# A change to a kernel

A Trainium2 kernel in Tile. Each change is traced through the code before it is run; then its result is given, and at the end why.

## The inputs

From the reference program:

~~~python
D_MODEL = 1024
BATCH = 1
SEQ = 1024
DEPTH = 1
CHUNK = 64
EPS = 1e-6
GDN_HEADS = 4
GDN_DK = 128
GDN_DV = 128
GDN_CONV = 4
ATT_HEADS = 8
ATT_DH = 64
ATT_BAND = 9
REL_CLIP = 128
D_FF = 2816
FFN_CONV = 3
KEY_A = GDN_HEADS * GDN_DK
VAL_A = GDN_HEADS * GDN_DV
WIDTH_B = ATT_HEADS * ATT_DH
IN_SIZES = (KEY_A, KEY_A, VAL_A, VAL_A, GDN_HEADS, GDN_HEADS,
            WIDTH_B, WIDTH_B, WIDTH_B, D_MODEL, D_MODEL)
IN_SPLITS = tuple(sum(IN_SIZES[:i + 1]) for i in range(len(IN_SIZES) - 1))
D_IN = sum(IN_SIZES)
CONV_A = 2 * KEY_A + VAL_A
kernel_name = "hybrid_gdn_bandattn_convffn"
_drawn_inputs = setup_inputs
def setup_inputs(seed: int = 0) -> dict:
    key = jax.random.key(seed)
    ks = jax.random.split(key, 20)
    f32 = jnp.float32
    nrm = lambda k, shape, s: jax.random.normal(k, shape, f32) * s
    gain = lambda k, shape: 1.0 + 0.02 * jax.random.normal(k, shape, f32)
    dt = jnp.exp(jax.random.uniform(ks[4], (DEPTH, GDN_HEADS), f32, np.log(1e-3), np.log(1e-1)))
    return {
        "x": nrm(ks[0], (BATCH, SEQ, D_MODEL), 1.0),
        "norm_mix_w": gain(ks[1], (DEPTH, D_MODEL)),
        "w_in": nrm(ks[2], (DEPTH, D_MODEL, D_IN), D_MODEL ** -0.5),
        "conv_qkv_w": nrm(ks[3], (DEPTH, GDN_CONV, CONV_A), GDN_CONV ** -0.5),
        "a_log": jnp.log(jax.random.uniform(ks[5], (DEPTH, GDN_HEADS), f32, 1.0, 16.0)),
        "dt_bias": dt + jnp.log(-jnp.expm1(-dt)),
        "gdn_norm_w": gain(ks[6], (DEPTH, GDN_DV)),
        "w_branch_a": nrm(ks[7], (DEPTH, VAL_A, D_MODEL), VAL_A ** -0.5),
        "w_branch_b": nrm(ks[8], (DEPTH, WIDTH_B, D_MODEL), WIDTH_B ** -0.5),
        "rel_bias": nrm(ks[9], (DEPTH, ATT_HEADS, 2 * REL_CLIP + 1), 0.5),
        "w_out": nrm(ks[10], (DEPTH, D_MODEL, D_MODEL), D_MODEL ** -0.5),
        "norm_ffn_w": gain(ks[11], (DEPTH, D_MODEL)),
        "w_up": nrm(ks[12], (DEPTH, D_MODEL, 2 * D_FF), D_MODEL ** -0.5),
        "conv_ffn_w": nrm(ks[13], (DEPTH, FFN_CONV, 2 * D_FF), FFN_CONV ** -0.5),
        "conv_ffn_b": nrm(ks[14], (DEPTH, 2 * D_FF), 0.02),
        "w_down": nrm(ks[15], (DEPTH, D_FF, D_MODEL), D_FF ** -0.5),
        "norm_final_w": gain(ks[16], (D_MODEL,)),
    }
def setup_inputs(seed=0):
    import zlib
    import numpy as np
    out = dict(_drawn_inputs(seed))
    spreads = {}
    factors = {'norm_mix_w': 4.481,
     'gdn_norm_w': 7.719,
     'norm_ffn_w': 13.458,
     'conv_ffn_b': 13.927,
     'norm_final_w': 8.202,
     'rel_bias': 3.069}
    for name, (base, spread) in spreads.items():
        noise = np.random.default_rng([zlib.crc32(name.encode()), seed]).standard_normal(out[name].shape)
        drawn = base * np.exp(spread * noise) if base else spread * noise
        out[name] = __import__('jax').numpy.asarray(drawn.astype(out[name].dtype))
    for name, factor in factors.items():
        out[name] = (out[name] * factor).astype(out[name].dtype)
    return out
~~~

## The kernel

This version passes the check below. Parts that the changes do not touch are left out, as marked.

~~~python
import itertools
import concourse.bass as bass
import concourse.tile as tile
from concourse import bass_utils, mybir
from concourse._compat import with_exitstack
from contextlib import ExitStack
F32 = mybir.dt.float32
F32R = mybir.dt.float32r
AF = mybir.ActivationFunctionType
ALU = mybir.AluOpType
AX = mybir.AxisListType
PSUM = bass.MemoryType.PSUM
DRAM = bass.MemoryType.DRAM
P = 128
D = 1024
KT = D // P
T = 1024
NT = T // P
HN = 512
CH = 64
GH = 4
AH = 8
FF = 2816
FT = FF // P
EPS = 1e-6
NEG = -1.0e30
GFILL = (1, 3, 4, 1, 0)
AFILL = (0, 0, 0)
AHEAD = 2
LEAD = 1
PRI = 4000
BAND = 640
@with_exitstack
def hybrid_kernel(ctx: ExitStack, tc: tile.TileContext, a, dbg=None):
    nc = tc.nc
    mm = nc.tensor.matmul
    dbg = dbg or {}
    def dump(name, ap):
        if name in dbg:
            nc.sync.dma_start(dbg[name], ap)
    cst = ctx.enter_context(tc.tile_pool(name="cst", bufs=1))
    wst = ctx.enter_context(tc.tile_pool(name="wst", bufs=2))
    big = ctx.enter_context(tc.tile_pool(name="big", bufs=1))
    sml = ctx.enter_context(tc.tile_pool(name="sml", bufs=8))
    stg = ctx.enter_context(tc.tile_pool(name="stg", bufs=2))
    dp = ctx.enter_context(tc.tile_pool(name="dp", bufs=1, space=DRAM))
    BH = big.tile([P, KT, T], F32R, name="BH")
    BL = big.tile([P, KT, T], F32R, name="BL")
    ident = cst.tile([P, P], F32, name="ident")
    mhalf = cst.tile([P, 16], F32, name="mhalf")
    nc.vector.memset(mhalf, -0.5)
    ones = cst.tile([P, 1], F32, name="ones")
    nc.vector.memset(ones, 1.0)
    def rsqrt(out, in_):
        n = in_.shape[-1]
        nc.gpsimd.tensor_tensor(out=out, in0=in_, in1=mhalf[:, 0:n], op=ALU.pow)
    def split(src, hi, lo, eng=None):
        nc.scalar.copy(hi, src)
        (eng or nc.gpsimd).tensor_tensor(out=lo, in0=src, in1=hi.bitcast(F32), op=ALU.subtract)
    def load_w(src, eng=None):
        nk = src.shape[1]
        raw = wst.tile([P, nk, P], F32, tag="raw", name="wraw")
        nc.sync.dma_start(raw, src)
        hi = wst.tile([P, nk, P], F32R, tag="hi", name="whi")
        lo = wst.tile([P, nk, P], F32R, tag="lo", name="wlo")
        split(raw, hi, lo, eng)
        return hi, lo
    def proj_into(ps, w, xh, xl, nk, e):
        wh, wl = w
        s = slice(e * HN, (e + 1) * HN)
        for k in range(nk):
            mm(ps[:, s], wh[:, k, :], xh[:, k, s], start=k == 0, stop=False)
            mm(ps[:, s], wh[:, k, :], xl[:, k, s], start=False, stop=False)
            mm(ps[:, s], wl[:, k, :], xh[:, k, s], start=False, stop=k == nk - 1)
    def proj(pool, w, xh, xl, nk):
        wh, wl = w
        ps = pool.tile([P, T], F32, tag="mm", name="psproj")
        for k in range(nk):
            for w_, x_, st, sp in ((wh, xh, k == 0, False), (wh, xl, False, False), (wl, xh, False, k == nk - 1)):
                for e in range(2):
                    s = slice(e * HN, (e + 1) * HN)
                    mm(ps[:, s], w_[:, k, :], x_[:, k, s], start=st, stop=sp)
        return ps
    def proj_half(w, xh, xl, nk, e, ps=None):
        wh, wl = w
        if ps is None:
            ps = psP.tile([P, HN], F32, tag="p", name="psph")
        s = slice(e * HN, (e + 1) * HN)
        for k in range(nk):
            mm(ps, wh[:, k, :], xh[:, k, s], start=k == 0, stop=False)
            mm(ps, wh[:, k, :], xl[:, k, s], start=False, stop=False)
            mm(ps, wl[:, k, :], xh[:, k, s], start=False, stop=k == nk - 1)
        return ps, s
    def norm_tile(t, xt, wb, pool, psum, tag):
        junk = pool.tile([P, D], F32, tag="nh", name="junk")
        ssq = sml.tile([P, 1], F32, tag="ssq", name="ssq")
        nc.scalar.activation(junk, xt, AF.Square, accum_out=ssq)
        ms = sml.tile([P, 1], F32, tag="ms", name="ms")
        nc.vector.tensor_scalar(out=ms, in0=ssq, scalar1=1.0 / D, scalar2=EPS, op0=ALU.mult, op1=ALU.add)
        rs = sml.tile([P, 1], F32, tag="rs", name="rs")
        rsqrt(rs, ms)
        ht = pool.tile([P, D], F32, tag="nh", name="ht")
        nc.vector.scalar_tensor_tensor(out=ht, in0=xt, scalar=rs, in1=wb, op0=ALU.mult, op1=ALU.mult)
        s = slice(t * P, (t + 1) * P)
        for e in range(2):
            ps = psum.tile([P, HN], F32, tag=tag, name="pst")
            for i in range(4):
                k = 4 * e + i
                nc.tensor.transpose(out=ps[:, i * P:(i + 1) * P], in_=ht[:, k * P:(k + 1) * P], identity=ident)
            pv = ps.rearrange("p (k t) -> p k t", t=P)
            ks = slice(4 * e, 4 * e + 4)
            nc.scalar.copy(BH[:, ks, s], pv)
            nc.vector.tensor_tensor(out=BL[:, ks, s], in0=pv, in1=BH.bitcast(F32)[:, ks, s], op=ALU.subtract)
    psx = ExitStack()
    psP = psx.enter_context(tc.tile_pool(name="psP", bufs=2, space=PSUM))
    psy = ExitStack()
    psa = psy.enter_context(tc.tile_pool(name="psa", bufs=3, space=PSUM))
    psc = psy.enter_context(tc.tile_pool(name="psc", bufs=3, space=PSUM))
    dO = dp.tile([GH, P, T], F32, name="dO")
    dG = dp.tile([2 * KT, P, T], F32, name="dG")
    def gate_steps(n):
        for _ in range(n):
            i = next(gates, None)
            if i is not None:
                yield from gate(i)
    def gate(i):
        w = load_w(a["w_tiles"][4 * GH + 12 + i])
        gt = stg.tile([P, T], F32, tag="gt", name="gt")
        for e in range(2):
            ps, s = proj_half(w, BH, BL, KT, e)
            nc.vector.tensor_mul(gt[:, s], ps, rb[:, s])
            nc.scalar.activation(gt[:, s], gt[:, s], AF.Tanh, scale=0.5)
            if e == 0:
                yield
        nc.sync.dma_start(dG[i], gt)
        yield
    gates = iter(range(2 * KT))
    def gate_fill(n):
        for _ in gate_steps(n):
            pass
    def weave(main, fill, n_main, n_fill, lead=0):
        done = 0
        for i, _ in enumerate(main):
            while done * n_main < (i + 1 + lead) * n_fill:
                next(fill, None)
                done += 1
        for _ in fill:
            pass
    gx = ExitStack()
    gw = gx.enter_context(tc.tile_pool(name="gw", bufs=1, reuse_waits="tile"))
    gp = gx.enter_context(tc.tile_pool(name="gp", bufs=1, reuse_waits="tile"))
    gc = gx.enter_context(tc.tile_pool(name="gc", bufs=1, reuse_waits="tile"))
    gd = gx.enter_context(tc.tile_pool(name="gd", bufs=2, space=DRAM))
    ones2 = gc.tile([P, P], F32, name="ones2")
    nc.vector.memset(ones2, 1.0)
    prm = gc.tile([P, 129], F32, name="prm")
    nc.sync.dma_start(prm, a["prm"])
    nw = prm[:, 49:57]
    rb = cst.tile([P, T], F32, name="rb")
    ws = []
    def first_split(e, step, wk=None):
        s = slice(e * HN, (e + 1) * HN)
        for q in range(2):
            xT = gp.tile([P, 4, HN], F32, tag="WQ", name="xT", bufs=3)
            for j in range(4):
                k = 4 * q + j
                if wk and k in wk:
                    first_w(k, wk[k])
                if j % step == 0:
# ... lines 170 to 174 left out
    def first_rms(e):
        s = slice(e * HN, (e + 1) * HN)
        psr = psa.tile([P, HN], F32, tag="a", name="psrb")
        for i in range(4):
            xt = gp.tile([P, D], F32, tag=("Kd", "U")[i % 2], name="xt", bufs=2)
            nc.sync.dma_start(xt, a["x"][(4 * e + i) * P:(4 * e + i + 1) * P, :])
            ssq = sml.tile([P, 1], F32, tag="ssq", name="ssq")
            nc.scalar.activation(xt, xt, AF.Square, accum_out=ssq)
            ms = sml.tile([P, 1], F32, tag="ms", name="ms")
            nc.vector.tensor_scalar(out=ms, in0=ssq, scalar1=1.0 / D, scalar2=EPS, op0=ALU.mult, op1=ALU.add)
            rs = sml.tile([P, 1], F32, tag="rs", name="rs")
            rsqrt(rs, ms)
            dg = gp.tile([P, P], F32, tag=("Zt", "tmp", "Z11", "B1")[i], name="dg")
# ... lines 188 to 190 left out
    wraw = wst.tile([P, KT, P], F32, tag="raw", name="wraw")
    whi = wst.tile([P, KT, P], F32R, tag="hi", name="whi")
    wlo = wst.tile([P, KT, P], F32R, tag="lo", name="wlo")
    def first_w(k0, k1):
        k = slice(k0, k1)
        nc.sync.dma_start(wraw[:, k], a["w_tiles"][GH][:, k])
        split(wraw[:, k], whi[:, k], wlo[:, k], nc.vector)
# ... lines 198 to 203 left out
    wba2 = gp.tile([P, KT, 32], F32R, tag="mb", name="wba2")
# ... lines 205 to 214 left out
    wraw, whi, wlo = (gw.tile([P, KT, P], dt, tag=tg, name="wv") for dt, tg in ((F32, "sq"), (F32R, "nKs"), (F32R, "Vs")))
# ... lines 216 to 220 left out
    cm = gp.tile([P, 640], F32, tag="O", name="cm")
# ... lines 222 to 224 left out
    cn = gc.tile([P, 384], F32, name="cn")
# ... lines 226 to 228 left out
    baf = gp.tile([P, T], F32, tag="zs", name="baf")
    def ba_half(e):
        s = slice(e * HN, (e + 1) * HN)
        psb = psc.tile([P, HN], F32, tag="c", name="psba")
        for k in range(KT):
            mm(psb[0:32], wba2[:, k, :], BH[:, k, s], start=k == 0, stop=False)
            mm(psb[0:32], wba2[:, k, :], BL[:, k, s], start=False, stop=k == KT - 1)
        nc.vector.tensor_mul(baf[0:32, s], psb[0:32], rb[0:32, s])
    fold = gc.tile([32, 8], F32, name="fold")
    nc.sync.dma_start(fold, a["fold"])
    def decays():
        psg = psa.tile([P, HN], F32, tag="a", name="psbat")
        for p in range(NT):
            mm(psg[:, p * 8:(p + 1) * 8], baf[0:32, p * P:(p + 1) * P], fold, start=True, stop=True)
        bav = psg[:, 0:64].rearrange("p (n c) -> p n c", c=8)
        beta = gc.tile([P, NT, GH], F32, name="beta")
        nc.scalar.activation(beta, bav[:, :, 0:GH], AF.Exp, scale=-1.0)
        nc.vector.tensor_scalar_add(beta, beta, 1.0)
        nc.vector.reciprocal(beta, beta)
        tt = gc.tile([P, NT, GH], F32, name="tt")
        nc.vector.tensor_tensor(out=tt, in0=bav[:, :, GH:8], in1=dtb.unsqueeze(1).broadcast_to([P, NT, GH]), op=ALU.add)
        mx = gc.tile([P, NT, GH], F32, name="mx")
        nc.vector.tensor_scalar_max(mx, tt, 0.0)
        na = gc.tile([P, NT, GH], F32, name="na")
        nc.vector.scalar_tensor_tensor(out=na, in0=mx, scalar=-2.0, in1=tt, op0=ALU.mult, op1=ALU.add)
        y = gc.tile([P, NT, GH], F32, name="y")
        nc.scalar.activation(y, na, AF.Exp)
        u1 = gc.tile([P, NT, GH], F32, name="u1")
        nc.vector.tensor_scalar_add(u1, y, 1.0)
        lnu = gc.tile([P, NT, GH], F32, name="lnu")
        nc.scalar.activation(lnu, u1, AF.Ln)
        dl = gc.tile([P, NT, GH], F32, name="dl")
        nc.vector.scalar_tensor_tensor(out=dl, in0=u1, scalar=-1.0, in1=y, op0=ALU.add, op1=ALU.subtract)
        ru = gc.tile([P, NT, GH], F32, name="ru")
        nc.vector.reciprocal(ru, u1)
        nc.vector.tensor_mul(dl, dl, ru)
        nc.vector.tensor_sub(lnu, lnu, dl)
        nc.vector.tensor_add(lnu, lnu, mx)
        g = gc.tile([P, NT, GH], F32, name="g")
        nc.vector.tensor_tensor(out=g, in0=lnu, in1=nea.unsqueeze(1).broadcast_to([P, NT, GH]), op=ALU.mult)
        ghi = gc.tile([P, NT, GH], F32R, name="ghi")
        glo = gc.tile([P, NT, GH], F32R, name="glo")
        split(g, ghi, glo)
        mleR = gc.tile([P, P], F32R, name="mleR")
        nc.scalar.copy(mleR, mle)
        mgtR = gc.tile([P, P], F32R, name="mgtR")
        nc.scalar.copy(mgtR, mgt)
        psd = psa.tile([P, HN], F32, tag="a", name="psdec")
        gf = g.rearrange("p n h -> p (n h)")
        for i, m in enumerate((mle, mle_sw, mgt, chA, chB)):
            mm(psd[:, i * 32:(i + 1) * 32], m, gf, start=True, stop=True)
        eg = gc.tile([P, 5, NT, GH], F32, name="eg")
        nc.scalar.activation(eg.rearrange("p f n h -> p (f n h)"), psd[:, 0:160], AF.Exp)
        neg0 = gc.tile([P, NT, GH], F32, name="neg0")
        nc.vector.tensor_scalar_mul(neg0, eg[:, 0], -1.0)
        ngt64 = gc.tile([P, CH], F32, name="ngt64")
        nc.vector.tensor_scalar_mul(ngt64, mgt64, -1.0)
        dump("eg", eg.rearrange("p f n h -> p (f n h)"))
        dump("beta", beta.rearrange("p n h -> p (n h)"))
        return beta, g, ghi, glo, mleR, mgtR, eg, neg0, ngt64
    ptA = []
    zts = []
    for i in range(2):
        t_ = gp.tile([P, NT, P], F32, name=f"ptA{i}")
        nc.gpsimd.memset(t_, 0.0)
        ptA.append(t_)
    for i in range(1):
        t_ = gp.tile([P, NT, P], F32, name=f"zt{i}")
        nc.gpsimd.memset(t_, 0.0)
        zts.append(t_)
    def bc3(ap, n):
        return ap.unsqueeze(2).broadcast_to([P, NT, n])
    def conv_silu(ti, out, w=None, ps0=None):
        w = w or load_w(a["w_tiles"][ti])
        tail = sml.tile([P, 4], F32, tag="tail", name="tail")
        for e in range(2):
            ps, s = proj_half(w, BH, BL, KT, e, ps0 and ps0(e))
            u = gw.tile([P, 4 + HN], F32, tag="u", name="u", bufs=2)
            if e == 0:
                nc.gpsimd.memset(u[:, 0:4], 0.0)
            else:
                nc.gpsimd.tensor_copy(u[:, 0:4], tail)
            nc.vector.tensor_mul(u[:, 4:], ps, rb[:, s])
            if e == 0:
                nc.gpsimd.tensor_copy(tail, u[:, HN:HN + 4])
            acc = gw.tile([P, HN], F32, tag="acc", name="acc", bufs=2)
# ... lines 315 to 318 left out
            th = gw.tile([P, HN], F32, tag="th", name="th", bufs=2)
# ... lines 320 to 326 left out
    def gdn_qkv(h, w=(None, None, None), ps0=None):
        WQ = gp.tile([P, NT, 256], F32, tag="WQ", name="WQ", bufs=3)
        kf = gw.tile([P, T], F32, tag="kf", name="kf")
        vf = gw.tile([P, T], F32, tag="vf", name="vf")
        return {"h": h, "WQ": WQ, "kf": kf, "vf": vf}, [
            conv_silu(GH + h, lambda e, s: kf[:, s], w[0]),
            conv_silu(h, lambda e, s: WQ[:, 4 * e:4 * e + 4, 64:192], w[1]),
            conv_silu(2 * GH + h, lambda e, s: vf[:, s], w[2], ps0)]
    def gdn_prep(c):
        h, WQ, kf, vf = c["h"], c["WQ"], c["kf"], c["vf"]
        qv = WQ[:, :, 64:192]
        m64 = [m_.unsqueeze(1).broadcast_to([P, NT, CH]) for m_ in (mgt64, mle64)]
        gms = []
        for m_, n_ in zip(m64, ("gs", "gi")):
            gh = gp.tile([P, NT, CH], F32R, tag="gmh", name=n_ + "h")
            gl = gp.tile([P, NT, CH], F32R, tag="gml", name=n_ + "l")
            en = nc.gpsimd if n_ == "gs" else nc.vector
            en.tensor_tensor(out=gh, in0=m_, in1=bc3(ghi.bitcast(F32)[:, :, h], CH), op=ALU.mult)
            en.tensor_tensor(out=gl, in0=m_, in1=bc3(glo.bitcast(F32)[:, :, h], CH), op=ALU.mult)
            gms.append((gh.rearrange("p n j -> p (n j)"), gl.rearrange("p n j -> p (n j)")))
        nKs = gw.tile([P, NT, P], F32, tag="nKs", name="nKs")
        Kd = gp.tile([P, NT, P], F32, tag="Kd", name="Kd", bufs=2)
        Vs = gw.tile([P, NT, P], F32, tag="Vs", name="Vs")
        ssk = gp.tile([P, NT], F32, tag="ssk", name="ssk", bufs=2)
        rk = gp.tile([P, NT], F32, tag="rk", name="rk", bufs=2)
        bv = gp.tile([P, NT], F32, tag="bv", name="bv", bufs=2)
        nb = gp.tile([P, NT], F32, tag="nb", name="nb", bufs=2)
        nks = gp.tile([P, NT], F32, tag="nks", name="nks", bufs=2)
        jk = gp.tile([P, P], F32, tag="jk", name="jk")
        pks = []
        for e in range(2):
            psk = psa.tile([P, HN], F32, tag="a", name="psk")
            for i in range(4):
                p = 4 * e + i
                nc.tensor.transpose(out=psk[:, i * P:(i + 1) * P], in_=kf[:, p * P:(p + 1) * P], identity=ident)
            pks.append(psk.rearrange("p (n d) -> p n d", d=P))
            nc.scalar.copy(nKs[:, 4 * e:4 * e + 4, :], pks[e])
            for i in range(4):
                nc.scalar.activation(jk, pks[e][:, i, :], AF.Square, accum_out=ssk[:, 4 * e + i:4 * e + i + 1])
        nc.vector.tensor_scalar_add(ssk, ssk, EPS)
        rsqrt(rk, ssk)
        nc.gpsimd.tensor_mul(bv, beta[:, :, h], rk)
        nc.gpsimd.tensor_mul(nb, bv, rk)
        nc.gpsimd.tensor_mul(nks, nb, neg0[:, :, h])
        for e in range(2):
            n = slice(4 * e, 4 * e + 4)
            for i in range(4):
                p = 4 * e + i
                nc.scalar.activation(Kd[:, p, :], pks[e][:, i, :], AF.Copy, scale=eg[:, 2, p, h:h + 1])
        mb = gp.tile([P, NT, CH], F32, tag="mb", name="mb")
        nc.gpsimd.tensor_tensor(out=mb, in0=ngt64.unsqueeze(1).broadcast_to([P, NT, CH]), in1=bc3(nb, CH), op=ALU.mult)
        for e in range(2):
            psv = psa.tile([P, HN], F32, tag="a", name="psv")
            for i in range(4):
                p = 4 * e + i
                nc.tensor.transpose(out=psv[:, i * P:(i + 1) * P], in_=vf[:, p * P:(p + 1) * P], identity=ident)
            nc.scalar.copy(Vs[:, 4 * e:4 * e + 4, :], psv.rearrange("p (n d) -> p n d", d=P))
        psd = psa.tile([P, HN], F32, tag="a", name="psd")
        mm(psd, mleR, gms[0][0], start=True, stop=False)
        mm(psd, mleR, gms[0][1], start=False, stop=True)
        decb = gp.tile([P, NT, CH], F32, tag="decb", name="decb")
        nc.scalar.activation(decb.rearrange("p n j -> p (n j)"), psd, AF.Exp)
        psd2 = psa.tile([P, HN], F32, tag="a", name="psd2")
        mm(psd2, mgtR, gms[1][0], start=True, stop=False)
        mm(psd2, mgtR, gms[1][1], start=False, stop=True)
        decT = gp.tile([P, NT, CH], F32, tag="decT", name="decT")
        nc.scalar.activation(decT.rearrange("p n j -> p (n j)"), psd2, AF.Exp)
        nc.vector.tensor_tensor(out=decT, in0=decT, in1=m64[1], op=ALU.mult)
        psG = psa.tile([P, HN], F32, tag="a", name="psG")
        for p in range(NT):
            for e in range(2):
                s = kf[:, p * P + e * CH:p * P + (e + 1) * CH]
                mm(psG[e * CH:(e + 1) * CH, p * CH:(p + 1) * CH], s, s, start=True, stop=True)
        nL = gp.tile([P, NT, CH], F32, tag="nL", name="nL")
        nc.vector.tensor_tensor(out=nL, in0=psG.rearrange("p (n j) -> p n j", j=CH), in1=decb, op=ALU.mult)
        nc.gpsimd.tensor_tensor(out=nL, in0=nL, in1=mb, op=ALU.mult)
        nc.gpsimd.tensor_tensor(out=nKs, in0=nKs, in1=bc3(nks, P), op=ALU.mult)
        nc.gpsimd.tensor_tensor(out=Vs, in0=Vs, in1=bc3(bv, P), op=ALU.mult)
        dL = gd.tile([4, NT, 32, 32], F32, tag="dL", name="dL")
        for b in range(4):
            o = (b % 2) * 32
            nc.sync.dma_start(dL[b].rearrange("n r c -> r n c"), nL[b * 32:(b + 1) * 32, :, o:o + 32])
        Lr = gp.tile([P, 32, 32], F32, tag="Lr", name="Lr")
        nc.sync.dma_start(Lr, bass.AP(tensor=dL.tensor, offset=dL.offset, ap=[[1024, 32], [0, 4], [1, 1024]]))
        c.update(nKs=nKs, Kd=Kd, Vs=Vs, decT=decT, nL=nL, Lr=Lr)
        psQ = psa.tile([P, HN], F32, tag="a", name="psQ")
        for p in range(NT):
            for e in range(2):
                mm(psQ[e * CH:(e + 1) * CH, p * CH:(p + 1) * CH], kf[:, p * P + e * CH:p * P + (e + 1) * CH],
                   WQ[:, p, 64 + e * CH:64 + (e + 1) * CH], start=True, stop=True)
        pt = ptA[h % 2]
        for e in range(2):
            r = slice(e * CH, (e + 1) * CH)
            nc.vector.tensor_tensor(out=pt[r, :, (1 - e) * CH:(2 - e) * CH],
                                    in0=psQ[r].rearrange("p (n j) -> p n j", j=CH), in1=decT[r], op=ALU.mult)
        c["pt"] = pt
    def gdn_solve(c):
        nL, Lr = c["nL"], c["Lr"]
        Zt = gp.tile([P, 8, 32], F32, tag="Zt", name="Zt")
        tmp = gp.tile([P, 8, 32], F32, tag="tmp", name="tmp")
        nc.vector.tensor_copy(tmp, E8)
        nc.vector.tensor_copy(Zt[:, :, 0:1], E8[:, :, 0:1])
        for i in range(1, 32):
            nc.vector.tensor_tensor(out=tmp[:, :, 0:i], in0=Zt[:, :, 0:i],
                                    in1=Lr[:, i:i + 1, 0:i].broadcast_to([P, 8, i]), op=ALU.mult)
            nc.vector.tensor_reduce(out=Zt[:, :, i:i + 1], in_=tmp[:, :, 0:i + 1], axis=AX.X, op=ALU.add)
        dZ = gd.tile([4, NT, 32, 32], F32, tag="dZ", name="dZ")
        nc.sync.dma_start(bass.AP(tensor=dZ.tensor, offset=dZ.offset, ap=[[256, P], [1, 256]]),
                          Zt.rearrange("p a c -> p (a c)"))
        zt = zts[0]
        for b in range(4):
            r = slice(b * 32, (b + 1) * 32)
            nc.sync.dma_start(zt[r, :, r], dZ[b].rearrange("n a c -> a n c"))
        Z11 = gp.tile([P, NT, 32], F32, tag="Z11", name="Z11")
        psx1 = psa.tile([P, HN], F32, tag="a", name="psB1")
        B1 = gp.tile([P, NT, 32], F32, tag="B1", name="B1")
        psx2 = psa.tile([P, HN], F32, tag="a", name="psZ21")
        for e in range(2):
            r0 = slice(e * CH, e * CH + 32)
            r1 = slice(e * CH + 32, (e + 1) * CH)
            nc.vector.transpose(out=Z11[r0], in_=zt[r0, :, r0])
            for p in range(NT):
                mm(psx1[r0, p * 32:(p + 1) * 32], nL[r1, p, 0:32], zt[r1, p, r1], start=True, stop=True)
            nc.scalar.copy(B1[r0].rearrange("p n j -> p (n j)"), psx1[r0, 0:256])
            for p in range(NT):
                mm(psx2[r0, p * 32:(p + 1) * 32], Z11[r0, p, :], B1[r0, p, :], start=True, stop=True)
            nc.scalar.copy(zt[r0, :, r1], psx2[r0, 0:256].rearrange("p (n j) -> p n j", j=32))
        WQ, nKs, Vs = c["WQ"], c["nKs"], c["Vs"]
        U = gp.tile([P, NT, P], F32, tag="U", name="U", bufs=2)
        for q in range(2):
            n = slice(4 * q, 4 * q + 4)
            psW = psa.tile([P, HN], F32, tag="a", name="psW")
            for i in range(4):
                mm(psW[:, i * P:(i + 1) * P], nKs[:, 4 * q + i, :], zt[:, 4 * q + i, :], start=True, stop=True)
            w4 = psW.rearrange("p (n e i) -> p n e i", e=2, i=CH)
            for e in range(2):
                nc.scalar.copy(WQ[:, n, e * 192:e * 192 + CH], w4[:, :, e, :])
            psU = psa.tile([P, HN], F32, tag="a", name="psU")
            for i in range(4):
                mm(psU[:, i * P:(i + 1) * P], zt[:, 4 * q + i, :], Vs[:, 4 * q + i, :], start=True, stop=True)
            nc.scalar.copy(U[:, n, :], psU.rearrange("p (n d) -> p n d", d=P))
        c["U"] = U
    def gdn_chain(c):
        h, WQ, U, Kd, pt = c["h"], c["WQ"], c["U"], c["Kd"], c["pt"]
        O = gp.tile([P, NT, P], F32, tag="O", name="O")
        c["O"] = O
        S = gp.tile([P, P], F32, tag="S", name="S", bufs=3)
        nc.vector.memset(S, 0.0)
        for p in range(NT):
            for e in range(2):
                r = slice(e * CH, (e + 1) * CH)
                rx = slice((1 - e) * CH, (2 - e) * CH)
                ps = psc.tile([P, P], F32, tag="c", name="psws")
                mm(ps, WQ[:, p, e * P:(e + 1) * P], S, start=True, stop=True)
                nc.vector.tensor_add(U[r, p, :], ps[r], U[r, p, :])
                nc.vector.tensor_scalar_mul(O[rx, p, :], ps[rx], eg[rx, 1, p, h:h + 1])
                ps2 = psc.tile([P, P], F32, tag="c", name="pss")
                mm(ps2, Kd[r, p, :], U[r, p, :], start=True, stop=True)
                S2 = gp.tile([P, P], F32, tag="S", name="S", bufs=3)
                nc.vector.scalar_tensor_tensor(out=S2, in0=S, scalar=eg[:, 3 + e, p, h:h + 1], in1=ps2,
                                               op0=ALU.mult, op1=ALU.add)
                S = S2
            ps3 = psc.tile([P, P], F32, tag="c", name="pso")
            mm(ps3, pt[:, p, :], U[:, p, :], start=True, stop=True)
            nc.vector.tensor_add(O[:, p, :], ps3, O[:, p, :])
            yield
    def gdn_z(c):
        h = c["h"]
        w = load_w(a["w_tiles"][3 * GH + h])
        zs = gp.tile([P, T], F32, tag="zs", name="zs")
        for e in range(2):
            ps, s = proj_half(w, BH, BL, KT, e)
            th = gw.tile([P, HN], F32, tag="th", name="zth", bufs=2)
            nc.vector.tensor_mul(zs[:, s], ps, rb[:, s])
            nc.scalar.activation(th, zs[:, s], AF.Tanh, scale=0.5)
            nc.vector.scalar_tensor_tensor(out=zs[:, s], in0=th, scalar=1.0, in1=zs[:, s], op0=ALU.add, op1=ALU.mult)
        c["zs"] = zs
    def gdn_rms(c):
        O = c["O"]
        sqq = gw.tile([P, NT, P], F32, tag="sq", name="sqq")
        nc.scalar.activation(sqq, c["WQ"][:, :, 64:192], AF.Square)
        psn = psc.tile([P, 8], F32, tag="c", name="psn")
        for p in range(NT):
            mm(psn[:, p:p + 1], sqq[:, p, :], ones, start=True, stop=True)
        sx = gp.tile([P, NT], F32, tag="sx", name="sx", bufs=2)
        for e in range(2):
            nc.scalar.copy(sx[(1 - e) * CH:(2 - e) * CH], psn[e * CH:(e + 1) * CH])
        sq = gp.tile([P, NT], F32, tag="sqo", name="sqo", bufs=2)
        jk = gp.tile([P, P], F32, tag="jk", name="jk")
        for p in range(NT):
            nc.scalar.activation(jk, O[:, p, :], AF.Square, accum_out=sq[:, p:p + 1])
        nc.vector.tensor_scalar(out=sx, in0=sx, scalar1=EPS, scalar2=EPS * 128.0 * 128.0, op0=ALU.add, op1=ALU.mult)
        m = gp.tile([P, NT], F32, tag="mo", name="mo", bufs=2)
        nc.vector.tensor_add(m, sq, sx)
        nc.vector.tensor_scalar_mul(m, m, 1.0 / 128.0)
        r = gp.tile([P, NT], F32, tag="ro", name="ro", bufs=2)
        rsqrt(r, m)
        for p in range(NT):
            nc.scalar.activation(O[:, p, :], O[:, p, :], AF.Copy, scale=r[:, p:p + 1])
    def gdn_out(c):
        h, O, zs = c["h"], c["O"], c["zs"]
        oaT = stg.tile([P, T], F32, tag="gt", name="oaT")
        for q in range(2):
            ps = psc.tile([P, HN], F32, tag="c", name="psoT")
            for i in range(4):
                nc.tensor.transpose(out=ps[:, i * P:(i + 1) * P], in_=O[:, 4 * q + i, :], identity=ident)
            s = slice(q * HN, (q + 1) * HN)
            pv = ps.rearrange("p (n e t) -> p n e t", e=2, t=CH)
            zv = zs[:, s].rearrange("p (n e t) -> p n e t", e=2, t=CH)
            ov = oaT[:, s].rearrange("p (n e t) -> p n e t", e=2, t=CH)
            for e in range(2):
                nc.vector.scalar_tensor_tensor(out=ov[:, :, e, :], in0=pv[:, :, 1 - e, :], scalar=gnw[:, 0:1],
                                               in1=zv[:, :, e, :], op0=ALU.mult, op1=ALU.mult)
        nc.sync.dma_start(dO[h], oaT)
        dump(f"oaT{h}", oaT)
    c, steps = gdn_qkv(0, ws, lambda e: psc.tile([P, HN], F32, tag="c", name="psph"))
    cs = [c]
    for e in range(2):
        next(steps[0])
        ba_half(e)
        next(steps[1])
        next(steps[2])
    beta, g, ghi, glo, mleR, mgtR, eg, neg0, ngt64 = decays()
    gdn_prep(cs[0])
    for h in range(-1, GH):
        with tc.high_priority(offset=PRI):
            if h >= 0:
                for _ in gdn_chain(cs[h]):
                    pass
            if h + 1 < GH:
                gdn_solve(cs[h + 1])
        if h >= 0:
            gdn_z(cs[h])
            gdn_rms(cs[h])
        if h + 2 < GH:
            c, steps = gdn_qkv(h + 2)
            cs.append(c)
            for i, q in enumerate(steps):
                for _ in q:
                    pass
                if i == 0 and h >= 0:
                    gdn_out(cs[h])
            gdn_prep(c)
        elif h >= 0:
            gate_fill(GFILL[h + 1] // 2)
            gdn_out(cs[h])
        gate_fill(GFILL[h + 1] if h + 2 < GH else GFILL[h + 1] - GFILL[h + 1] // 2)
    gx.close()
    psy.close()
    psz = ExitStack()
    psS = psz.enter_context(tc.tile_pool(name="psS", bufs=2, space=PSUM, reuse_waits="tile"))
    psT = psz.enter_context(tc.tile_pool(name="psT", bufs=2, space=PSUM, reuse_waits="tile"))
    obx = ExitStack()
    obp2 = obx.enter_context(tc.tile_pool(name="obp2", bufs=1, side="right"))
    obT = obp2.tile([P, 4, T], F32, name="obT")
    ax = ExitStack()
    ap_ = ax.enter_context(tc.tile_pool(name="ap", bufs=1, reuse_waits="tile"))
    aq1 = ax.enter_context(tc.tile_pool(name="aq1", bufs=1, reuse_waits="tile"))
    aqx = ExitStack()
    aq0 = aqx.enter_context(tc.tile_pool(name="aq0", bufs=1, side="right", reuse_waits="tile"))
    PT = []
    for i in range(2):
        ph = ap_.tile([P, 6, 256], F32R, name=f"PTh{i}")
        pl = ap_.tile([P, 6, 256], F32R, name=f"PTl{i}")
        for t_ in (ph, pl):
            nc.gpsimd.memset(t_.bitcast(F32)[:, 5, 0:P], 0.0)
            nc.gpsimd.memset(t_.bitcast(F32)[:, 0, P:256], 0.0)
        PT.append((ph, pl))
    W0 = 4 * GH
    def att_qkv(pr, c):
        c["pr"] = pr
        aq = (aq0, aq1)[pr % 2]
        Q = [aq.tile([P, T], F32R, tag=f"Q{j}", name=f"Q{j}") for j in range(2)]
        Kh = [aq.tile([P, T], F32R, tag=f"Kh{j}", name=f"Kh{j}") for j in range(2)]
        Kl = aq.tile([P, T], F32R, tag="Kl", name="Kl")
        V = aq.tile([P, NT, 256], F32R, tag="V", name="V")
        Vb = V.bitcast(F32)
        vT = ap_.tile([P, T], F32, tag="vT", name="vT")
        def q_half(w, e):
            ps, s = proj_half(w, BH, BL, KT, e)
            nc.vector.tensor_mul(ps, ps, rb[:, s])
            for j in range(2):
                r = slice(j * 64, (j + 1) * 64)
                x = slice((1 - j) * 64, (2 - j) * 64)
                nc.scalar.activation(Q[j][r, s], ps[r], AF.Copy, scale=0.125)
                nc.vector.scalar_tensor_tensor(out=Q[j][x, s], in0=ps[r], scalar=0.125, in1=Q[j].bitcast(F32)[r, s],
                                               op0=ALU.mult, op1=ALU.subtract)
        def k_half(w, e):
            ps, s = proj_half(w, BH, BL, KT, e)
            nc.vector.tensor_mul(ps, ps, rb[:, s])
            for j in range(2):
                r = slice(j * 64, (j + 1) * 64)
                x = slice((1 - j) * 64, (2 - j) * 64)
                nc.scalar.copy(Kh[j][r, s], ps[r])
                nc.scalar.copy(Kh[j][x, s], ps[r])
                nc.vector.tensor_tensor(out=Kl[r, s], in0=ps[r], in1=Kh[j].bitcast(F32)[r, s], op=ALU.subtract)
        def v_half(e):
            ps = psP.tile([P, HN], F32, tag="p", name="psvt")
            for t in range(4):
                nc.tensor.transpose(out=ps[:, t * P:(t + 1) * P], in_=vT[:, (4 * e + t) * P:(4 * e + t + 1) * P],
                                    identity=ident)
            pv = ps.rearrange("p (n j d) -> p n j d", j=2, d=64)
            n = slice(4 * e, 4 * e + 4)
            for j in range(2):
                nc.scalar.copy(V[:, n, j * 192:j * 192 + 64], pv[:, :, j, :])
                nc.vector.tensor_tensor(out=V[:, n, 64 + j * 64:128 + j * 64], in0=pv[:, :, j, :],
                                        in1=Vb[:, n, j * 192:j * 192 + 64], op=ALU.subtract)
        w = load_w(a["w_tiles"][W0 + 8 + pr])
        for e in range(2):
            ps, s = proj_half(w, BH, BL, KT, e)
            nc.vector.tensor_mul(vT[:, s], ps, rb[:, s])
            yield
        wq = load_w(a["w_tiles"][W0 + pr])
        wk = load_w(a["w_tiles"][W0 + 4 + pr])
        c.update(Q=Q, Kh=Kh, Kl=Kl, V=V)
        q_half(wq, 0)
        yield
        v_half(0)
        k_half(wk, 0)
        yield
        v_half(1)
        q_half(wq, 1)
        yield
        k_half(wk, 1)
        yield
    def att_head(c, j):
        pr = c["pr"]
        h = 2 * pr + j
        Q, Kh, Kl, V = c["Q"][j], c["Kh"][j], c["Kl"], c["V"]
        own = slice(j * 64, (j + 1) * 64)
        bias = ap_.tile([P, BAND], F32, tag="bias", name="bias", bufs=2)
        nc.sync.dma_start(bias, a["rel"][h])
        nc.vector.memset(bias[64:128, 0:64], NEG)
        nc.vector.memset(bias[0:64, BAND - 64:BAND], NEG)
        def scores(t):
            nk = min(t + 1, 5)
            k0 = t + 1 - nk
            n = nk * P
            o = P if nk == 5 else 0
            pss = psS.tile([P, T], F32, tag="s", name="pss")
            pieces = ((0, 384), (384, 640)) if nk == 5 else ((0, max(n, 256)),)
            q = Q[:, t * P:(t + 1) * P]
            for s0, s1 in pieces:
                ks = slice(k0 * P + s0, k0 * P + s1)
                mm(pss[:, o + s0:o + s1], q, Kh[:, ks], start=True, stop=False)
            for s0, s1 in pieces:
                ks = slice(k0 * P + s0, k0 * P + s1)
                mm(pss[:, o + s0:o + s1], q[own], Kl[own, ks], start=False, stop=True)
            Sb = ap_.tile([P, BAND], F32, tag="Sb", name="Sb", bufs=4)
            st_ = sml.tile([P, 4], F32, tag="ast", name="ast")
# ... lines 677 to 684 left out
        def weighted(t, Sb, nk, k0):
# ... lines 686 to 688 left out
            for i0 in range(0, nk, 3):
                m = min(3, nk - i0)
                psp = psT.tile([P, 384], F32, tag="t", name="psp")
# ... lines 692 to 702 left out
            pso = psT.tile([P, 256], F32, tag="t", name="pso")
# ... lines 704 to 707 left out
            cor = ap_.tile([P, 256], F32, tag="cor", name="cor")
# ... lines 709 to 711 left out
        for t in range(NT):
            yield lambda t=t: scores(t), lambda x, t=t: weighted(t, *x)
    def att_pair(c):
        todo = []
        for j in range(2):
            for sc, wt in att_head(c, j):
                todo.append((wt, sc()))
                if len(todo) > AHEAD:
                    w, x = todo.pop(0)
                    w(x)
                    yield
        for w, x in todo:
            w(x)
            yield
    mws = ExitStack()
    c = {}
    for _ in att_qkv(0, c):
        pass
    for pr in range(4):
        if pr == 3:
            aqx.close()
            mwa = mws.enter_context(tc.tile_pool(name="mwa", bufs=1, side="right", reuse_waits="tile"))
            oh = mwa.tile([P, 4, T], F32R, name="oh")
            ol = mwa.tile([P, 4, T], F32R, name="ol")
            for k in range(4):
                oaT = stg.tile([P, T], F32, tag="gt", name="oaT")
                nc.sync.dma_start(oaT, dO[k])
                split(oaT, oh[:, k, :], ol[:, k, :], nc.vector)
        nxt = {}
        ng = AFILL[pr] if pr < 3 else 2 * KT
        fill = itertools.chain(att_qkv(pr + 1, nxt) if pr < 3 else (), gate_steps(ng))
        weave(att_pair(c), iter(fill), 16, (6 if pr < 3 else 0) + 2 * min(ng, 4), LEAD)
        c = nxt
    dump("obT", obT)
    ax.close()
    wop = ExitStack()
    wo1 = wop.enter_context(tc.tile_pool(name="wo1", bufs=1, reuse_waits="tile"))
    def load_wout(k, pool):
        raw = wst.tile([P, KT, P], F32, tag="raw", name="woraw")
        nc.sync.dma_start(raw.rearrange("p k c -> p (k c)"), a["w_out"][k * P:(k + 1) * P, :])
        hi = pool.tile([P, D], F32R, name=f"woh{k}")
        lo = pool.tile([P, D], F32R, name=f"wol{k}")
        split(raw.rearrange("p k c -> p (k c)"), hi, lo, nc.vector)
        return hi, lo
    mwx = ExitStack()
    mw = mwx.enter_context(tc.tile_pool(name="mw", bufs=1, reuse_waits="tile"))
    gtp = mwx.enter_context(tc.tile_pool(name="gtp", bufs=4, reuse_waits="tile"))
    bh = mw.tile([P, 4, T], F32R, name="bh")
    bl = mw.tile([P, 4, T], F32R, name="bl")
# ... lines 761 to 763 left out
    for o in range(KT):
        wa = load_w(a["w_ba_t"][o])
        wb_ = load_w(a["w_bb_t"][o])
        for e in range(2):
            ta = gtp.tile([P, HN], F32, tag="gt", name="ta")
            nc.sync.dma_start(ta, dG[o][:, e * HN:(e + 1) * HN])
            tb = gtp.tile([P, HN], F32, tag="gt", name="tb")
# ... lines 771 to 782 left out
    wo2 = wop.enter_context(tc.tile_pool(name="wo2", bufs=1, reuse_waits="tile"))
# ... lines 784 to 786 left out
    psA = psx.enter_context(tc.tile_pool(name="psA", bufs=2, space=PSUM, reuse_waits="tile"))
    psN = psx.enter_context(tc.tile_pool(name="psN", bufs=2, space=PSUM, reuse_waits="tile"))
    xp = ctx.enter_context(tc.tile_pool(name="xp", bufs=1, side="right", reuse_waits="tile"))
    x2 = xp.tile([P, NT, D], F32, name="x2")
    with tc.tile_pool(name="n2", bufs=2, reuse_waits="tile") as n2:
        wf = n2.tile([P, D], F32, tag="wf", name="wf", bufs=1)
        nc.sync.dma_start(wf, a["norm_ffn_w"].partition_broadcast(P))
        for t in range(NT):
            nc.sync.dma_start(x2[:, t, :], a["x"][t * P:(t + 1) * P, :])
            ps = psA.tile([P, D], F32, tag="mm", name="psout")
# ... lines 797 to 806 left out
        ps0 = psA.tile([P, T], F32, tag="mm", name="psproj")
# ... lines 808 to 812 left out
    fc = ctx.enter_context(tc.tile_pool(name="fc", bufs=1, reuse_waits="tile"))
    fw = ctx.enter_context(tc.tile_pool(name="fw", bufs=2, reuse_waits="tile"))
    cf = fc.tile([P, 2 * FT, 3], F32, name="cf")
    nc.sync.dma_start(cf, a["conv_ffn"])
    nc.vector.tensor_scalar_mul(cf[:, 0:FT, :], cf[:, 0:FT, :], 0.5)
    bf = fc.tile([P, 2 * FT], F32, name="bf")
    nc.sync.dma_start(bf, a["conv_ffn_b"])
    nc.vector.tensor_scalar_mul(bf[:, 0:FT], bf[:, 0:FT], 0.5)
    wn = fc.tile([P, D], F32, name="wn")
    nc.sync.dma_start(wn, a["norm_final_w"].partition_broadcast(P))
    def ff_conv(i, ps=None):
        if ps is None:
            ps = proj(psF, load_w(a["w_up"][i]), BH, BL, KT)
        y = fw.tile([P, T], F32, tag="y", name="yf", bufs=4)
        nc.scalar.activation(y, ps, AF.Identity, scale=cf[:, i, 2:3], bias=bf[:, i:i + 1])
        for j in (1, 2):
            nc.vector.scalar_tensor_tensor(out=y[:, j:T], in0=ps[:, 0:T - j], scalar=cf[:, i, 2 - j:3 - j],
                                           in1=y[:, j:T], op0=ALU.mult, op1=ALU.add)
        return y
    yg0 = ff_conv(0, ps0)
    psx.close()
    psF = ctx.enter_context(tc.tile_pool(name="psF", bufs=4, space=PSUM, reuse_waits="tile"))
    def ff_act(f):
        yg = ff_conv(f) if f else yg0
        th = fw.tile([P, T], F32, tag="y", name="thf", bufs=4)
        nc.scalar.activation(th, yg, AF.Tanh)
# ... lines 839 to 841 left out
        ah = fw.tile([P, T], F32R, tag="ah", name="ah", bufs=4)
        al = fw.tile([P, T], F32R, tag="al", name="al", bufs=4)
        split(yu, ah, al)
        raw = wst.tile([P, KT, P], F32, tag="raw", name="wdraw")
        rv = raw.rearrange("p k c -> p (k c)")
        nc.sync.dma_start(rv, a["w_down"][f * P:(f + 1) * P, :])
        wh = fw.tile([P, D], F32R, tag="wh", name="wdh", bufs=4)
        wl = fw.tile([P, D], F32R, tag="wl", name="wdl", bufs=4)
# ... lines 850 to 852 left out
    def down_part(ps, t, grp, start, stop, es=(0, 1)):
        s = slice(t * P, (t + 1) * P)
        n = len(grp)
        for i, (ah, al, wh, wl) in enumerate(grp):
            for l_, r_, st_, sp in ((ah, wh, start and i == 0, False), (ah, wl, False, False),
                                    (al, wh, False, stop and i == n - 1)):
                for e in es:
                    mm(ps[:, halves[e]], l_[:, s], r_[:, halves[e]], start=st_, stop=sp)
    def psd_tile():
        return psF.tile([P, D], F32, tag="mm", name="psd")
    def ff_down(grp):
        for t in range(NT):
            ps = psd_tile()
            down_part(ps, t, grp, True, True)
            nc.vector.tensor_add(x2[:, t, :], ps, x2[:, t, :])
    def ff_last(g1, g2):
# ... lines 869 to 873 left out
        for t in range(NT - 1):
            ps = pss[t] if t < ahead else psd_tile()
            if t >= ahead:
                down_part(ps, t, g1, True, False)
            down_part(ps, t, g2, False, True)
            nc.vector.tensor_add(x2[:, t, :], ps, x2[:, t, :])
            jk = fw.tile([P, D], F32, tag="y", name="jkf", bufs=4)
            ssq = sml.tile([P, 1], F32, tag="ssq", name="ssqf")
            nc.scalar.activation(jk, x2[:, t, :], AF.Square, accum_out=ssq)
            ms = sml.tile([P, 1], F32, tag="ms", name="msf")
            nc.vector.tensor_scalar(out=ms, in0=ssq, scalar1=1.0 / D, scalar2=EPS, op0=ALU.mult, op1=ALU.add)
            rs = sml.tile([P, 1], F32, tag="rs", name="rsf")
            rsqrt(rs, ms)
            ot = fw.tile([P, D], F32, tag="y", name="ot", bufs=4)
# ... lines 888 to 890 left out
        jk = fw.tile([P, D], F32, tag="y", name="jkf", bufs=4)
        ot = fw.tile([P, D], F32, tag="y", name="ot", bufs=4)
        ssq = sml.tile([P, 2], F32, tag="ssq2", name="ssqf", bufs=1)
        ms = sml.tile([P, 2], F32, tag="ms2", name="msf", bufs=1)
        rs = sml.tile([P, 1], F32, tag="rs", name="rsf")
        for i, e in enumerate(halves):
            ps = psd_tile()
            down_part(ps, t, g1, True, False, (i,))
# ... lines 899 to 901 left out
            if i == 0:
                nc.vector.tensor_scalar(out=ms[:, 0:1], in0=ssq[:, 0:1], scalar1=1.0 / D, scalar2=EPS,
                                        op0=ALU.mult, op1=ALU.add)
                nc.vector.tensor_mul(ot[:, e], x2[:, t, e], wn[:, e])
            else:
                nc.vector.scalar_tensor_tensor(out=ms[:, 1:2], in0=ssq[:, 1:2], scalar=1.0 / D, in1=ms[:, 0:1],
                                               op0=ALU.mult, op1=ALU.add)
# ... lines 909 to 914 left out
    G = 2
    grps = []
    for f0 in range(0, FT, G):
        grps.append([ff_act(f) for f in range(f0, f0 + G)])
        if f0 and f0 + G < FT:
            ff_down(grps[-2])
    ff_last(grps[-2], grps[-1])
def layout(inp):
# ... lines 923 to 925 left out
    def col_tiles(w):
        k, n = w.shape
        return np.ascontiguousarray(w.reshape(k // P, P, n // P, P).transpose(2, 1, 0, 3))
# ... lines 929 to 937 left out
    r["w_down"] = np.ascontiguousarray(f["w_down"][0])
    rows = lambda v: np.broadcast_to(v[None, :], (P, v.size))
    r["prm"] = np.concatenate(
        [f["conv_qkv_w"][0].reshape(4, 12, P).transpose(2, 1, 0).reshape(P, 48), f["gdn_norm_w"][0].reshape(P, 1),
# ... lines 942 to 961 left out
def kernel(**inputs):
    import concourse.bacc as bacc
    nc = bacc.Bacc("TRN2", target_bir_lowering=False, num_devices=1,
                   dynamic_dma_scratch_size=1024)
    arrays = layout(inputs)
    a = {n: nc.dram_tensor(n, v.shape, mybir.dt.from_np(v.dtype), kind="ExternalInput").ap() for n, v in arrays.items()}
    a["out"] = nc.dram_tensor("out_0_dram", (T, D), F32, kind="ExternalOutput").ap()
    with tile.TileContext(nc) as tc:
        hybrid_kernel(tc, a)
    r = bass_utils.run_bass_kernel_spmd(nc, [arrays], core_ids=[0])
    return r.results[0]["out_0_dram"].reshape(1, T, D)
~~~

## The check

Each version is built for the chip and then run in the instruction-level simulator with its race detector on. The run must end, and the outputs must be finite and agree with the reference within bounds. A version can fail by a data race, a semaphore race, a deadlock, NaN or inf, wrong values, a read of memory that it has not written, or a refusal by the build. The simulator fills memory that was never written with NaN and refuses most reads of bytes that still belong to an earlier tile. Tile gives a tile its slot at its first write; tiles of one tag take their slots in the order in which the code first writes them, while other ready work may be reordered; a deadlock over slots is found when the kernel is built. The race detector takes semaphore waits and drains, with what follows from them, as order. Queue order serves between TensorE's matmuls and transposes, except in the row-tile case below; on another engine it does not order a compute instruction's write after an earlier compute instruction's read, whatever the distance. It also counts as data races, when nothing orders them, two engines on one PSUM bank and 32-partition quadrant, reads included; two matmuls from different row tiles of one tiling mode into one bank and quadrant; and two Pool instructions in which different Q7 cores both read or both write the same 16 partitions, the cores being counted from each operand's start partition. A wait on an engine's compute instruction covers its earlier compute instructions. Most reads of SBUF or PSUM bytes last written under another tensor's name are refused, padding included.

## Change 1, to the kernel above

~~~diff
--- before.py
+++ after.py
@@ -24,7 +24,7 @@
 FT = FF // P
 EPS = 1e-6
 NEG = -1.0e30
-GFILL = (1, 3, 4, 1, 0)
+GFILL = (2, 1, 1, (1, 1, 1), (1, 1, 1))
 AFILL = (0, 0, 0)
 AHEAD = 2
 LEAD = 1
@@ -437,6 +437,8 @@
         for b in range(4):
             r = slice(b * 32, (b + 1) * 32)
             nc.sync.dma_start(zt[r, :, r], dZ[b].rearrange("n a c -> a n c"))
+    def gdn_apply(c):
+        nL, zt = c["nL"], zts[0]
         Z11 = gp.tile([P, NT, 32], F32, tag="Z11", name="Z11")
         psx1 = psa.tile([P, HN], F32, tag="a", name="psB1")
         B1 = gp.tile([P, NT, 32], F32, tag="B1", name="B1")
@@ -549,28 +551,31 @@
     beta, g, ghi, glo, mleR, mgtR, eg, neg0, ngt64 = decays()
     gdn_prep(cs[0])
     for h in range(-1, GH):
-        with tc.high_priority(offset=PRI):
-            if h >= 0:
-                for _ in gdn_chain(cs[h]):
-                    pass
-            if h + 1 < GH:
-                gdn_solve(cs[h + 1])
+        more = h + 2 < GH
+        if h >= 0:
+            for _ in gdn_chain(cs[h]):
+                pass
+        if h + 1 < GH:
+            gdn_solve(cs[h + 1])
         if h >= 0:
             gdn_z(cs[h])
             gdn_rms(cs[h])
-        if h + 2 < GH:
+        if more:
             c, steps = gdn_qkv(h + 2)
             cs.append(c)
-            for i, q in enumerate(steps):
-                for _ in q:
-                    pass
-                if i == 0 and h >= 0:
-                    gdn_out(cs[h])
+        fill = [lambda i=i: list(steps[i]) for i in range(3)] if more else [lambda i=i: gate_fill(GFILL[h + 1][i]) for i in range(3)]
+        fill[0]()
+        if h >= 0:
+            gdn_out(cs[h])
+        fill[1]()
+        if h >= 0 and h + 1 < GH:
+            gdn_apply(cs[h + 1])
+        fill[2]()
+        if more:
             gdn_prep(c)
-        elif h >= 0:
-            gate_fill(GFILL[h + 1] // 2)
-            gdn_out(cs[h])
-        gate_fill(GFILL[h + 1] if h + 2 < GH else GFILL[h + 1] - GFILL[h + 1] // 2)
+            gate_fill(GFILL[h + 1])
+        if h < 0:
+            gdn_apply(cs[h + 1])
     gx.close()
     psy.close()
     psz = ExitStack()
~~~

### Trace

1. The hunks in diff order.
 - `GFILL` becomes `(2, 1, 1, (1, 1, 1), (1, 1, 1))`. It touches gate counts only: tags `raw`, `hi`, `lo`, `gt`, PSUM `psP` and DRAM `dG`.
 - `gdn_solve` ends after the `zt` loads. The rest becomes `gdn_apply(c)`: `Z11`, `B1`, four kinds of `psa` tile (`psB1`, `psZ21`, `psW`, `psU`), writes of `WQ`, `U` and `zt`, reads of `nL`, `zt`, `nKs` and `Vs`.
 - The main loop drops `tc.high_priority(offset=PRI)`, wraps the three convolution or gate parts in `fill[0..2]`, places `gdn_out` after `fill[0]`, and calls `gdn_apply(cs[h + 1])` after `fill[1]` for 0 <= h < 3, or at the end of the body for h = -1.

2. Gate counts. For h = -1, 0, 1, `more` is true and `gate_fill(GFILL[h + 1])` receives the ints 2, 1, 1. For h = 2 and 3, `more` is false and `GFILL[3][i]`, `GFILL[4][i]` give 1 three times. The total is 2+1+1+3+3 = 10 gates, where the earlier version made 1+3+4+1+0 = 9. The attention part asks `gate_steps(16)` at `pr == 3`, and `next(gates, None)` returns None after the remaining 6, so all 16 `dG[i]` are written. No tuple reaches `range`. Closed by `if i is not None`.

3. Names and closures. `gdn_apply` takes `nL, zt = c["nL"], zts[0]`; its later `WQ, nKs, Vs = c["WQ"], c["nKs"], c["Vs"]` moved with the body. `c["U"] = U` is set there. Each chain needs `U`: `gdn_chain(cs[0])` at h = 0 follows the apply at the end of h = -1; `gdn_chain(cs[1])` at h = 1 follows the apply at h = 0; the same for heads 2 and 3, the last at h = 2, where `h + 1 < GH` is 3 < 4. The lambdas bind `i=i`, read `h` and `steps` in the same trip, and are called there. `list(steps[i])` drains the generator. Closed: no name is missing.

4. Trip h = -1 by hand. `more` is 1 < 4, true. No chain runs. `gdn_solve(cs[0])` reads `nL`-derived `Lr` of head 0, writes `Zt`, `dZ` and `zt`. `gdn_qkv(1)` makes `WQ`, `kf`, `vf`; `fill[0]`, `fill[1]`, `fill[2]` run the three convolutions. The middle apply is skipped, since `h >= 0` is false. Then `gdn_prep(c)` runs for head 1, then two gates, and only then `if h < 0: gdn_apply(cs[h + 1])`, that is, apply of head 0. In the earlier version the whole solve of head 0 was written before `gdn_prep` of head 1.

5. Question: do head 0's tiles survive the prep of head 1? The tags are `nKs = gw.tile([P, NT, P], F32, tag="nKs", name="nKs")`, `Vs = gw.tile(..., tag="Vs", ...)` and `nL = gp.tile(..., tag="nL", ...)`. `gw` and `gp` are opened with `bufs=1`, and none of these calls overrides it. So each tag has one slot. Head 0 holds that slot until its last reader. Those readers are in `gdn_apply(cs[0])`: `mm(psx1[...], nL[r1, p, 0:32], zt[r1, p, r1], ...)`, `mm(psW[...], nKs[:, 4 * q + i, :], zt[...])` and `mm(psU[...], zt[...], Vs[:, 4 * q + i, :])`. A tile is released only after all its accessors, so head 1's `nKs` cannot have its first write until the `psW` matmuls of head 0 have run.

6. Can those readers run ahead of the waiting writes, given that ready work may be reordered? They need PSUM tiles of `psa`, tag `a`, with `bufs=3`. Head 1's prep first writes eight tiles of that tag in this order: `psk`, `psk`, `psv`, `psv`, `psd`, `psd2`, `psG`, `psQ`. Apply of head 0 comes after them: `psB1`, `psZ21`, then `psW`, `psU` for q = 0 and 1. First writes within a tag follow the code, so `psB1` of head 0 is at least ninth.

7. Slots of tag `a`, run forward. The first `psk` takes slot 0 by transposes of `kf`. Its evacuation is `nc.scalar.copy(nKs[:, 4 * e:4 * e + 4, :], pks[e])`, a first write of head 1's `nKs`, which waits for head 0's `nKs`. So slot 0 stays held. The second `psk` takes slot 1; its copy also writes `nKs` and waits. Even if the Square activations and the `Kd` activations were issued ahead, the copies still hold both tiles. The first `psv` can take slot 2; its evacuation `nc.scalar.copy(Vs[:, 4 * e:4 * e + 4, :], ...)` waits for head 0's `Vs`, read by `psU` of head 0. The second `psv` finds no slot free. Everything behind it in tag `a`, including `psB1`, waits.

8. The cycle is then: `nKs` of head 1 waits for `psW` of head 0; `psW` waits for a slot behind `psk` and `psv` of head 1; these wait for `nKs` and `Vs` of head 1. No arm of it can be skipped, because head 0's `gdn_apply` has no other PSUM pool. `reuse_waits="tile"` on `gw` and `gp` cannot provide a second slot or remove a pending reader. Even with more `psa` slots, `nL` of head 1 would wait for the `psB1` matmuls of head 0, and `psG` would stay held behind it.

9. Would it instead be an overwrite that the simulator refuses as a read of another tile's bytes? That would require the slot to be given away before release. The slot goes to head 1 only on release, and release depends on the later reads, so the accesses wait rather than overlap.

10. Remaining trips, briefly. At h = 0, `gdn_apply(cs[1])` follows `fill[1]` and precedes `gdn_prep(cs[2])`, so `nKs`, `Vs` and `nL` of head 1 are read before head 2 writes that slot. `U` has `bufs=2`, and `U` of head 0 ends with `gdn_chain(cs[0])`. `WQ` has three slots, and head 3's at h = 1 reuses head 0's, whose last reader is `gdn_rms(cs[0])` at h = 0. `zt` is one fixed tile: the solve of head 2 at h = 1 overwrites it after the apply of head 1 at h = 0. Last trip h = 3: no solve or apply, and `gdn_out(cs[3])` follows `fill[0]`. These trips close; only h = -1 has the reversed order.

11. Other lines: `conv_silu` is partly left out, but its printed tiles `u`, `acc` and `th` have two slots and no use of `nKs`, `Vs` or tag `a`, so it does not open the cycle. Dropping `high_priority` changes the order of ready work and adds no slot.

12. Weighing. The only fault found is the slot cycle at h = -1: head 1's prep is written before head 0's apply while `nKs`, `Vs` and `nL` are single-slot. It holds on every schedule that respects first-write order, and is met while the kernel is being built, before any value is computed. The forecast is a deadlock over slots.

Verdict before the run: it deadlocks (chance of passing: 3 in 100).

### Result

The version deadlocked.

~~~text
DeadlockException: Deadlock detected!
Tile gih_1048 (needed by I-1050, InstTensorTensor from kernel.py::344) is waiting for a slot of tag 'gmh' of pool 'gp' (bufs=1); all of that tag's slots are held by gsh_1044.
Tile gil_1049 (needed by I-1051, InstTensorTensor from kernel.py::345) is waiting for a slot of tag 'gml' of pool 'gp' (bufs=1); all of that tag's slots are held by gsl_1045.
Tile sqq_2495 (needed by I-2496, InstActivation from kernel.py::509) is waiting for a slot of tag 'sq' of pool 'gw' (bufs=1); all of that tag's slots are held by sqq_1652.
Tile nKs_1052 (needed by I-1066, InstTensorCopy from kernel.py::363) is waiting for a slot of tag 'nKs' (without tag= or offset=, a tile's tag is its name) of pool 'gw' (bufs=1); all of that tag's slots are held by nKs_614.
Tile Vs_1054 (needed by I-1101, InstTensorCopy from kernel.py::383) is waiting for a slot of tag 'Vs' (without tag= or offset=, a tile's tag is its name) of pool 'gw' (bufs=1); all of that tag's slots are held by Vs_616.
Tile psv_1102 (needed by I-1103, InstMatmult from kernel.py::382) is waiting for a slot of tag 'a' of pool 'psa' (bufs=3); all of that tag's slots are held by psk_1061, psk_1071, psv_1096.
Tile tmp_2359 (needed by I-2360, InstTensorCopy from kernel.py::427) is waiting for a slot of tag 'tmp' (without tag= or offset=, a tile's tag is its name) of pool 'gp' (bufs=1); all of that tag's slots are held by tmp_1516.
Tile Zt_2358 (needed by I-2361, InstTensorCopy from kernel.py::428) is waiting for a slot of tag 'Zt' (without tag= or offset=, a tile's tag is its name) of pool 'gp' (bufs=1); all of that tag's slots are held by Zt_1515.
Tile kf_1691 (needed by I-1736, InstTensorScalarPtr from kernel.py::325) is waiting for a slot of tag 'kf' (without tag= or offset=, a tile's tag is its name) of pool 'gw' (bufs=1); all of that tag's slots are held by kf_802.
[cut]
~~~

## Trying a fix

Steps 5 to 8 found it: `nKs_1052` and `Vs_1054` wait for `nKs_614` and `Vs_616`, while `psk_1061`, `psk_1071` and `psv_1096` fill tag `a` before `psv_1102`. A repair can write head 0's apply before head 1's prep; the existing call after `fill[1]()` can serve.

~~~diff
--- before.py
+++ after.py
@@ -569,5 +569,5 @@
             gdn_out(cs[h])
         fill[1]()
-        if h >= 0 and h + 1 < GH:
+        if h + 1 < GH:
             gdn_apply(cs[h + 1])
         fill[2]()
@@ -575,6 +575,4 @@
             gdn_prep(c)
             gate_fill(GFILL[h + 1])
-        if h < 0:
-            gdn_apply(cs[h + 1])
     gx.close()
     psy.close()
~~~

Head 0's reads of `nKs`, `Vs` and `nL` now precede head 1's prep in code, as in the later trips, so the single slots and the three slots of tag `a` can be released. Each head is still applied once before its chain. No tile or space is added. The remaining risk is a second fault hidden by the deadlock, from the dropped priority or the new order; every printed tag seems to close, so a pass is likely. Chance of passing: 90 in 100.

The patched version passed the check.

The run confirms that writing head 0's apply before head 1's prep builds and passes; the patched version was not run on a chip. The patch cures the fault. It gives up the separate place for the first apply: at h = -1 it now comes before `fill[2]` and the two gates in code. The code also shows another place, between `fill[2]()` and `gdn_prep(c)`, which this run did not test.

## Why change 1 failed

The deciding rule is that tiles of one tag are first written in code order and that a slot is kept until its tile's last reader. It comes from the stated behaviour of Tile. Before the change the whole of `gdn_solve(cs[h + 1])`, with the readers of `nKs`, `Vs` and `nL`, stood before the next `gdn_prep(c)` on every trip, so one slot per tag was enough.

On a chip. The build stops while the instructions are being ordered, so no program exists and nothing reaches a chip.

The trace in hindsight. No printed result contradicts the forecast; steps 5 to 7 and the cycle in step 8 decided the case, and they hold. The counts hold when redone: eight `psa` tiles in one prep, so `psB1` is at least ninth; gates 2+1+1+3+3 = 10 against 9 before, leaving 6. The result bears out step 9: the build stopped over slots that were waited for. The remark in step 8 about more `psa` slots was not run, and it goes too far. It names a wait of head 1's `nL` for head 0's `psB1` matmuls, but `psB1` itself waits only for a slot of tag `a`. With enough slots it would get one and `psG` would be released, so that wait alone is not a cycle. With the printed three slots the cycle stands. Step 11 speaks of `conv_silu`, which is partly left out, but the verdict does not rest on it. Step 10's later trips are consistent with the patched version, which keeps their order.

To carry over. When a routine is split and its second half is moved later, list the single-slot tiles that half still reads and look, on the first trip too, for new tiles of those tags first written in between. Such a write waits for the later reads. It deadlocks when those reads in turn wait for something that the waiting write holds up, as here the slots of the shared PSUM tag. PSUM tiles in between that can be released without that write do no harm.
